# A change to a kernel

A Trainium2 kernel in Tile. Each change is traced through the code before it is run; then its result is given, and at the end why.

## The inputs

From the reference program:

~~~python
D_MODEL = 2048
BATCH = 1
SEQ = 512
DEPTH = 2
HEAD_DIM = 128
N_HEADS_NA = 6
N_HEADS_DIL = 6
N_HEADS_MEM = 4
W_NA = N_HEADS_NA * HEAD_DIM
W_DIL = N_HEADS_DIL * HEAD_DIM
W_MEM = N_HEADS_MEM * HEAD_DIM
MIX_WIDTH = W_NA + W_DIL + W_MEM
IN_SPLITS = (W_NA,) * 4 + (W_DIL,) * 4 + (W_MEM,) * 2
IN_COLS = sum(IN_SPLITS)
N_MEM = 256
GRID_W = 64
NA_WIN_ROWS = 8
NA_WIN_COLS = 16
NA_QCOL_BLOCK = 16
NA_KCOL_BLOCK = 32
DIL_CONFIGS = ((128, 1), (512, 4), (2048, 16))
ROPE_THETA = 10000.0
EPS = 1e-6
NEG = -1e30
SCALE = HEAD_DIM ** -0.5
kernel_name = "hybrid_natten_dilated_memory_encoder"
_drawn_inputs = setup_inputs
def setup_inputs(seed: int = 0) -> dict:
    key = jax.random.key(seed)
    ks = jax.random.split(key, 10)
    f32 = jnp.float32
    x = jax.random.normal(ks[0], (BATCH, SEQ, D_MODEL), f32)
    mem = jax.random.normal(ks[1], (BATCH, N_MEM, D_MODEL), f32)
    norm_g = 1.0 + 0.02 * jax.random.normal(ks[2], (DEPTH, D_MODEL), f32)
    w_in = jax.random.normal(ks[3], (DEPTH, D_MODEL, IN_COLS), f32) * D_MODEL ** -0.5
    na_rpb = 0.02 * jax.random.normal(ks[4], (DEPTH, N_HEADS_NA, 2 * NA_WIN_ROWS - 1, 2 * NA_WIN_COLS - 1), f32)
    mem_norm_g = 1.0 + 0.02 * jax.random.normal(ks[5], (D_MODEL,), f32)
    w_mem_kv = jax.random.normal(ks[6], (DEPTH, D_MODEL, 2 * W_MEM), f32) * D_MODEL ** -0.5
    w_out = jax.random.normal(ks[7], (DEPTH, MIX_WIDTH, D_MODEL), f32) * MIX_WIDTH ** -0.5
    final_g = 1.0 + 0.02 * jax.random.normal(ks[8], (D_MODEL,), f32)
    return {"x": x, "mem": mem, "norm_g": norm_g, "w_in": w_in, "na_rpb": na_rpb,
            "mem_norm_g": mem_norm_g, "w_mem_kv": w_mem_kv, "w_out": w_out, "final_g": final_g}
def setup_inputs(seed=0):
    import zlib
    import numpy as np
    out = dict(_drawn_inputs(seed))
    spreads = {}
    factors = {'norm_g': 8.0, 'na_rpb': 8.0, 'mem_norm_g': 8.0, 'final_g': 2.864}
    for name, (base, spread) in spreads.items():
        noise = np.random.default_rng([zlib.crc32(name.encode()), seed]).standard_normal(out[name].shape)
        drawn = base * np.exp(spread * noise) if base else spread * noise
        out[name] = __import__('jax').numpy.asarray(drawn.astype(out[name].dtype))
    for name, factor in factors.items():
        out[name] = (out[name] * factor).astype(out[name].dtype)
    return out
~~~

## The kernel

This version passes the check below.

~~~python
import math
from contextlib import ExitStack
import concourse.bass as bass
import concourse.tile as tile
from concourse import mybir
from concourse.masks import make_identity
from concourse._compat import with_exitstack
F32 = mybir.dt.float32
F32R = mybir.dt.float32r
I32 = mybir.dt.int32
BF16 = mybir.dt.bfloat16
AF = mybir.ActivationFunctionType
ALU = mybir.AluOpType
AX = mybir.AxisListType
PSUM = bass.MemoryType.PSUM
DRAM = bass.MemoryType.DRAM
P = 128
T = 512
D = 2048
KO = D // P
NL = 2
H_NA, H_DL, H_M = 6, 6, 4
NMEM = 256
SCALE = P ** -0.5
EPS = 1e-6
NEG = -1e30
W_HALF = 1024
AHEAD = 3
W_BUFS = 4
U_BUFS = 62
LAST = 2
NA_TIMES = (5.0, 1.3, 2.5)
DIL_TIMES = (7.0, 1.3, 3.0)
MEM_TIMES = (4.0, 0.7, 3.0)
FIRST_LOADS = (1, 3, 2, 2, 2, 2, 2, 2)
SEQ = (
    [("v", 0)]
    + [(s, h) for h in range(2) for s in ("naq", "nak")]
    + [("mk", h) for h in range(H_M)]
    + [("mv", 0)]
    + [("mq", h) for h in range(H_M)]
    + [(s, h) for h in range(2, 4) for s in ("naq", "nak")]
    + [("v", 1)]
    + [(s, h) for h in range(4, 6) for s in ("naq", "nak")]
    + [(s, h) for h in range(2) for s in ("dlq", "dlk")]
    + [("v", 2)]
    + [(s, h) for h in range(2, 6) for s in ("dlq", "dlk")]
    + [("g", j) for j in range(16)]
    + [("o", j) for j in range(16)]
)
MIX = [("m", h) for h in range(H_M)] + [("na", h) for h in range(H_NA)] + [("dl", h) for h in range(H_DL)]
NA_KB = [(0, 2), (0, 3), (1, 4), (2, 4)]
NA_OFF = [384, 0, 0, 640]
@with_exitstack
def hybrid_kernel(ctx: ExitStack, tc: tile.TileContext, xT, memT, gains, rpbw, wts, cs_tab, dil_tab, na_tab, outT):
    nc = tc.nc
    cpool = ctx.enter_context(tc.tile_pool(name="cpool", bufs=1))
    sb = ctx.enter_context(tc.tile_pool(name="sb", bufs=2))
    ps = ctx.enter_context(tc.tile_pool(name="ps", bufs=1, space=PSUM))
    dpool = ctx.enter_context(tc.tile_pool(name="dpool", bufs=1, space=DRAM))
    uid = [0]
    def nm(s):
        uid[0] += 1
        return f"{s}_{uid[0]}"
    def f32t(tag, bufs, n=T):
        return sb.tile([P, n], F32, tag=tag, bufs=bufs, name=nm(tag))
    def f32rt(tag, bufs, n=T):
        return sb.tile([P, n], F32R, tag=tag, bufs=bufs, name=nm(tag))
    def u32():
        return f32t("u", U_BUFS)
    def u32r():
        return f32rt("u", U_BUFS)
    def tmp(n=T):
        return sb.tile([P, T], F32, tag="tmp", bufs=4, name=nm("tmp"))[:, :n]
    def acc_bank():
        return ps.tile([P, T], F32, tag="acc", bufs=4, name=nm("acc"))
    def sc_bank():
        return ps.tile([P, T], F32, tag="sc", bufs=3, name=nm("sc"))
    def stat():
        return sb.tile([P, 1], F32, tag="stat", bufs=24, name=nm("stat"))
    ident = cpool.tile([P, P], F32, tag="ident", name="ident")
    make_identity(nc, ident)
    ones = cpool.tile([P, P], F32, tag="ones", name="ones")
    nc.gpsimd.memset(ones, 1.0)
    g_sb = cpool.tile([P, 4 * KO], F32, tag="g_sb", name="g_sb")
    nc.sync.dma_start(out=g_sb, in_=gains)
    dil_sb = cpool.tile([P, 7 * P], F32, tag="dil_sb", name="dil_sb")
    namask = cpool.tile([P, 7 * P], F32, tag="namask", name="namask")
    rope_c = cpool.tile([P, T], F32, tag="rope_c", name="rope_c")
    rope_s = cpool.tile([P, T], F32, tag="rope_s", name="rope_s")
    rstd = cpool.tile([P, T], F32, tag="rstd", name="rstd")
    rstd_tok = cpool.tile([P, 4], F32, tag="rstd_tok", name="rstd_tok")
    rstd_m = cpool.tile([P, NMEM], F32, tag="rstd_m", name="rstd_m")
    rstd_mtok = cpool.tile([P, 2], F32, tag="rstd_mtok", name="rstd_mtok")
    ssq = cpool.tile([P, T], F32, tag="ssq", name="ssq")
    xs = dpool.tile([KO, P, T], F32, tag="xs", name="xs")
    stream = []
    for layer in range(NL):
        at = 0
        for key in SEQ:
            tiles = 4 if key[0] in ("v", "mv") else 1
            if layer + 1 < NL or key not in [("o", j) for j in range(KO - LAST, KO)]:
                stream += [(layer, key, at + i // 2, i % 2) for i in range(2 * tiles)]
            at += tiles
    ready = []
    used = [0]
    first_loads = []
    def load_half(layer, at, half, pieces=1):
        raw, hi, lo = f32t("wr", W_BUFS, W_HALF), f32rt("wh", W_BUFS, W_HALF), f32rt("wl", W_BUFS, W_HALF)
        n = W_HALF // pieces
        for c in range(0, W_HALF, n):
            nc.sync.dma_start(out=raw[:, c:c + n], in_=wts[layer, at, :, half * W_HALF + c:half * W_HALF + c + n])
            split(raw[:, c:c + n], hi[:, c:c + n], lo[:, c:c + n])
        return hi, lo
    def next_half(layer, key):
        n = used[0]
        assert stream[n][:2] == (layer, key)
        while len(ready) < min(n + 1 + AHEAD, len(stream)):
            m = len(ready)
            if m < len(FIRST_LOADS):
                for _ in range(FIRST_LOADS[m]):
                    first_loads.pop(0)()
            ready.append(load_half(stream[m][0], stream[m][2], stream[m][3], 2 if m == 0 else 1))
        used[0] += 1
        w, ready[n] = ready[n], None
        return w
    def split(x, hi, lo):
        nc.scalar.copy(hi, x)
        nc.vector.tensor_tensor(lo, x, hi.bitcast(F32), ALU.subtract)
        return hi, lo
    def split_scaled(x, g, hi, lo):
        nc.scalar.activation(hi, x, AF.Copy, scale=g)
        nc.vector.scalar_tensor_tensor(lo, x, g, hi.bitcast(F32), ALU.mult, ALU.subtract)
        return hi, lo
    clock = [0.0]
    steps = []
    def pump():
        while steps and steps[0][0] <= clock[0]:
            steps.pop(0)[1]()
    def flush():
        while steps:
            steps.pop(0)[1]()
    def mm3(out, a, b, start, stop):
        nc.tensor.matmul(out, lhsT=a[0], rhs=b[0], start=start, stop=False)
        nc.tensor.matmul(out, lhsT=a[0], rhs=b[1], start=False, stop=False)
        nc.tensor.matmul(out, lhsT=a[1], rhs=b[0], start=False, stop=stop)
        clock[0] += 3 * out.shape[-1] / 2400.0
    def gemm_t(l, key, act, n=T):
        acc = acc_bank()
        for half in range(2):
            hi, lo = next_half(l, key)
            for k8 in range(8):
                ko = half * 8 + k8
                sl = slice(k8 * P, (k8 + 1) * P)
                mm3(acc[:, :n], (hi[:, sl], lo[:, sl]), act[ko], ko == 0, ko == KO - 1)
                pump()
        return acc
    def gemm_v(l, key, act, ntok, hook=None):
        accs = [acc_bank() for _ in range(ntok)]
        for q in range(8):
            hi, lo = next_half(l, key)
            if hook is not None:
                hook(q)
            for t in range(ntok):
                ts = slice(t * P, (t + 1) * P)
                for kk in range(2):
                    ko = 2 * q + kk
                    sl = slice(kk * 512, (kk + 1) * 512)
                    mm3(accs[t], (act[ko][0][:, ts], act[ko][1][:, ts]), (hi[:, sl], lo[:, sl]),
                        ko == 0, ko == KO - 1)
                    pump()
        return accs
    def add_square(src, first, n=T, acc=None):
        acc = ssq if acc is None else acc
        if first:
            nc.scalar.activation(acc[:, :n], src, AF.Square)
        else:
            sq = tmp(n)
            nc.scalar.activation(sq, src, AF.Square)
            nc.vector.tensor_tensor(acc[:, :n], acc[:, :n], sq, ALU.add)
    def rsqrt(out, src_ps, n):
        a = sb.tile([P, 4], F32, tag="rs", bufs=4, name=nm("rs"))[:, :n]
        nc.vector.tensor_scalar(a, src_ps, 1.0 / D, EPS, ALU.mult, ALU.add)
        u = sb.tile([P, 4], F32, tag="rs", bufs=4, name=nm("rs"))[:, :n]
        nc.vector.tensor_single_scalar(u.bitcast(I32), a.bitcast(I32), 1, op=ALU.logical_shift_right)
        nc.vector.tensor_scalar(out.bitcast(I32), u.bitcast(I32), -1.0, 1597463007.0, ALU.mult, ALU.add)
        for _ in range(3):
            nc.vector.tensor_tensor(u, out, out, ALU.mult)
            nc.vector.scalar_tensor_tensor(u, u, -0.5, a, ALU.mult, ALU.mult)
            nc.vector.scalar_tensor_tensor(out, u, 1.5, out, ALU.add, ALU.mult)
    def rms_scales(bc, tok, n, *accs):
        nt = n // P
        pt = sc_bank()
        for t in range(nt):
            for i, acc in enumerate(accs):
                nc.tensor.matmul(pt[:, t:t + 1], lhsT=acc[:, t * P:(t + 1) * P], rhs=ones[:, 0:1],
                                 start=i == 0, stop=i == len(accs) - 1)
        rsqrt(tok, pt[:, :nt], nt)
        pb = sc_bank()
        for t in range(nt):
            dg = sb.tile([P, P], F32, tag="dg", bufs=2, name=nm("dg"))
            nc.vector.tensor_scalar(dg, ident, tok[:, t:t + 1], None, ALU.mult)
            nc.tensor.matmul(pb[:, t * P:(t + 1) * P], lhsT=ones, rhs=dg, start=True, stop=True)
        if bc is not None:
            nc.scalar.copy(bc, pb[:, :n])
        return pb
    def attend(q, score, v, order, first, gap, wait):
        out = u32()
        probs, pts, bank = {}, {}, []
        def scores(qt):
            probs[qt] = score(qt)
        def transposes(n):
            tr = sc_bank()
            qs = order[n][1]
            w = len(qs) * P
            for i, (qt, col) in enumerate(qs):
                nc.tensor.transpose(tr[:, i * P:(i + 1) * P], probs[qt][:, col:col + P], ident)
            clock[0] += len(qs) * 0.107
            pts[n] = split(tr[:, :w], f32rt("pth", 2)[:, :w], f32rt("ptl", 2)[:, :w])
        def values(n):
            kt, qs = order[n]
            if n == 0:
                bank.append(ps.tile([P, T], F32, tag="pv", bufs=1, name=nm("pv")))
            c0 = qs[0][0] * P
            mm3(bank[0][:, c0:c0 + len(qs) * P], v[kt], pts.pop(n), n == 0, n == len(order) - 1)
            if n == len(order) - 1:
                nc.scalar.copy(out, bank[0])
        at = clock[0] + first
        for qt in range(4):
            steps.append((at, lambda qt=qt: scores(qt)))
            at += gap
        at += wait
        for n in range(len(order) + 1):
            if n < len(order):
                steps.append((at, lambda n=n: transposes(n)))
            if n > 0:
                steps.append((at, lambda n=n - 1: values(n)))
            at += 2 * gap
        steps.sort(key=lambda s: s[0])
        return out
    def softmax(s, w, neg_max, scale, src):
        l = stat()
        nc.scalar.activation(s[:, :w], src, AF.Exp, bias=neg_max, scale=scale, accum_out=l)
        r = stat()
        nc.vector.reciprocal(r, l)
        nc.vector.tensor_scalar(s[:, :w], s[:, :w], r, None, ALU.mult)
        return s
    def biased_scores(q, k, qt, k0, k1, bias):
        w = k1 - k0
        sc = sc_bank()
        qs = slice(qt * P, (qt + 1) * P)
        mm3(sc[:, :w], (q[0][:, qs], q[1][:, qs]), (k[0][:, k0:k1], k[1][:, k0:k1]), True, True)
        s = f32t("p", 4)
        neg_max = stat()
        nc.vector.tensor_tensor_reduce(out=s[:, :w], in0=sc[:, :w], in1=bias, scale=-1.0, scalar=3e38,
                                       op0=ALU.add, op1=ALU.min, accum_out=neg_max)
        return softmax(s, w, neg_max, -1.0, s[:, :w])
    def na_head(l, h, q, k, v):
        e = sb.tile([P, 384], F32, tag="e", bufs=2, name=nm("e"))
        nc.sync.dma_start(out=e, in_=rpbw[l, h])
        nab = sb.tile([P, 7 * P], F32, tag="nab", bufs=1, name=nm("nab"))
        ev = e.rearrange("p (r u c) -> p u r c", r=8, u=3)
        def score(cb):
            if cb == 0:
                for off, b0, nb in ((0, 0, 3), (384, 1, 2), (640, 0, 2)):
                    o = nab[:, off:off + nb * P].rearrange("p (u r c) -> p u r c", u=nb, r=8)
                    m = namask[:, off:off + nb * P].rearrange("p (u r c) -> p u r c", u=nb, r=8)
                    nc.gpsimd.tensor_tensor(o, ev[:, b0:b0 + nb], m, ALU.add)
            k0, k1 = NA_KB[cb]
            w = (k1 - k0) * P
            return biased_scores(q, k, cb, k0 * P, k1 * P, nab[:, NA_OFF[cb]:NA_OFF[cb] + w])
        order = []
        for kt in (0, 3, 1, 2):
            order.append((kt, [(cb, (kt - NA_KB[cb][0]) * P) for cb in range(4) if NA_KB[cb][0] <= kt < NA_KB[cb][1]]))
        return attend(q, score, v, order, *NA_TIMES)
    def dil_head(q, k, v):
        def score(qt):
            return biased_scores(q, k, qt, 0, T, dil_sb[:, (3 - qt) * P:(7 - qt) * P])
        return attend(q, score, v, [(kt, [(qt, kt * P) for qt in range(4)]) for kt in range(4)], *DIL_TIMES)
    def mem_head(q, mk, v):
        def score(qt):
            sc = sc_bank()
            qs = slice(qt * P, (qt + 1) * P)
            mm3(sc[:, :NMEM], (q[0][:, qs], q[1][:, qs]), mk, True, True)
            neg_max = stat()
            nc.vector.tensor_reduce(neg_max, sc[:, :NMEM], AX.X, ALU.max, negate=True)
            return softmax(f32t("p", 4), NMEM, neg_max, 1.0, sc[:, :NMEM])
        return attend(q, score, v, [(kt, [(qt, kt * P) for qt in range(4)]) for kt in range(2)], *MEM_TIMES)
    def act_tile(l, ko, x):
        return split_scaled(x, g_sb[:, l * KO + ko:l * KO + ko + 1], u32r(), u32r())
    xraw = []
    def load_x():
        x = f32t("p", 4)
        nc.sync.dma_start(out=x, in_=xT[len(xraw)])
        xraw.append(x)
    first_loads += [load_x] * KO
    act = []
    for l in range(NL):
        mem = []
        macc = sb.tile([P, NMEM], F32, tag="e", bufs=2, name=nm("macc")) if l == 0 else None
        def memory_tile():
            raw = u32()
            k2 = len(mem) // 2
            nc.sync.dma_start(out=raw.rearrange("p (k n) -> p k n", k=2),
                              in_=memT[2 * k2:2 * k2 + 2].rearrange("k p n -> p k n"))
            hi, lo = u32r(), u32r()
            for i in range(2):
                ko, c = 2 * k2 + i, slice(i * NMEM, (i + 1) * NMEM)
                mem.append(split_scaled(raw[:, c], g_sb[:, 2 * KO + ko:2 * KO + ko + 1], hi[:, c], lo[:, c]))
                if l == 0:
                    add_square(raw[:, c], ko == 0, NMEM, macc)
        def beside_first(q):
            if l == 0:
                for ko in range(len(act), min(2 * q + 4, KO)):
                    x = xraw[ko]
                    act.append(act_tile(0, ko, x))
                    add_square(x, ko == 0)
            if q == (6 if l == 0 else 1):
                rms_scales(rstd, rstd_tok, T, ssq)
        def qk_tile(key, scale):
            acc = gemm_t(l, key, act)
            t = u32()
            nc.vector.scalar_tensor_tensor(t, acc, scale, rstd, ALU.mult, ALU.mult)
            return split(t, u32r(), u32r())
        def rope_tile(key, scale):
            acc = gemm_t(l, key, act)
            t, u = u32(), tmp()
            nc.vector.scalar_tensor_tensor(t, acc, scale, rope_c, ALU.mult, ALU.mult)
            nc.vector.scalar_tensor_tensor(u[64:], acc[:64], scale, rope_s[:64], ALU.mult, ALU.mult)
            nc.vector.scalar_tensor_tensor(u[:64], acc[64:], scale, rope_s[64:], ALU.mult, ALU.mult)
            nc.vector.tensor_tensor(t, t, u, ALU.add)
            return split(t, u32r(), u32r())
        def v_split(accs, scales):
            out = []
            for t, acc in enumerate(accs):
                out.append(split_scaled(acc, scales[:, t:t + 1], u32r(), u32r()))
            return out
        def head_v(v, i):
            return [(hi[:, i * P:(i + 1) * P], lo[:, i * P:(i + 1) * P]) for hi, lo in v]
        def memory_heads():
            if l == 0:
                rms_scales(rstd_m, rstd_mtok, NMEM, macc)
            mk = []
            for h in range(H_M):
                if h % 2 == 0:
                    hi, lo = u32r(), u32r()
                t = tmp(NMEM)
                c = slice((h % 2) * NMEM, (h % 2 + 1) * NMEM)
                acc = gemm_t(l, ("mk", h), mem, NMEM)
                nc.vector.tensor_tensor(t, acc[:, :NMEM], rstd_m, ALU.mult)
                mk.append(split(t, hi[:, c], lo[:, c]))
            mv = v_split(gemm_v(l, ("mv", 0), mem, 2), rstd_mtok)
            for h in range(H_M):
                o["m", h] = mem_head(qk_tile(("mq", h), SCALE), mk[h], head_v(mv, h))
        o = {}
        for n in range(H_NA + H_DL):
            if n % 4 == 0:
                v = v_split(gemm_v(l, ("v", n // 4), act, 4, beside_first if n == 0 else None), rstd_tok)
                if n == 0:
                    if l == 0:
                        nc.sync.dma_start(out=namask, in_=na_tab)
                        nc.sync.dma_start(out=dil_sb, in_=dil_tab)
                    nc.sync.dma_start(out=rope_c, in_=cs_tab[0])
                    nc.sync.dma_start(out=rope_s, in_=cs_tab[1])
                    nc.gpsimd.tensor_tensor(rope_c, rope_c, rstd, ALU.mult)
                    nc.gpsimd.tensor_tensor(rope_s, rope_s, rstd, ALU.mult)
            if n == 2:
                memory_heads()
            if n < H_NA:
                q = qk_tile(("naq", n), SCALE)
                k = qk_tile(("nak", n), 1.0)
                for _ in range(4 if n < 2 else 0):
                    memory_tile()
                o["na", n] = na_head(l, n, q, k, head_v(v, n % 4))
            else:
                q = rope_tile(("dlq", n - H_NA), SCALE)
                k = rope_tile(("dlk", n - H_NA), 1.0)
                o["dl", n - H_NA] = dil_head(q, k, head_v(v, n % 4))
        mix = []
        for j, head in enumerate(MIX):
            acc = gemm_t(l, ("g", j), act)
            z, e = tmp(), tmp()
            nc.vector.tensor_tensor(z, acc, rstd, ALU.mult)
            nc.scalar.activation(e, z, AF.Exp, scale=-1.0)
            nc.vector.tensor_scalar(e, e, 1.0, None, ALU.add)
            nc.vector.reciprocal(e, e)
            y = o[head]
            nc.vector.tensor_tensor(y, y, z, ALU.mult)
            nc.vector.tensor_tensor(y, y, e, ALU.mult)
            mix.append(split(y, u32r(), u32r()))
        assert not steps
        act = []
        out = []
        for j in range(KO if l + 1 < NL else KO - LAST):
            old = f32t("p", 4)
            nc.sync.dma_start(out=old, in_=xT[j] if l == 0 else xs[j])
            acc = gemm_t(l, ("o", j), mix)
            x = u32()
            nc.vector.tensor_tensor(x, acc, old, ALU.add)
            add_square(x, j == 0)
            if l + 1 < NL:
                nc.sync.dma_start(out=xs[j], in_=x)
                act.append(act_tile(l + 1, j, x))
            else:
                nc.scalar.activation(x, x, AF.Copy, scale=g_sb[:, 3 * KO + j:3 * KO + j + 1])
                out.append(x)
    cols = range(KO - LAST, KO)
    olds, ws = [], []
    for j in cols:
        old = f32t("p", 4)
        nc.sync.dma_start(out=old, in_=xs[j])
        olds.append(old)
        ws.append([])
        for c in range(4):
            raw = u32()
            nc.sync.dma_start(out=raw, in_=wts[NL - 1, 80 - KO + j, :, c * T:(c + 1) * T])
            ws[-1].append(split(raw, u32r(), u32r()))
        out.append(u32())
    n = T // 2
    spans = [slice(0, n), slice(n, T)]
    squares = [[ssq[:, ts]] for ts in spans]
    def project(half, i):
        ts, j = spans[half], cols[i]
        acc = acc_bank()
        for ko in range(KO):
            w, sl = ws[i][ko // 4], slice(ko % 4 * P, (ko % 4 + 1) * P)
            mm3(acc[:, :n], (w[0][:, sl], w[1][:, sl]), (mix[ko][0][:, ts], mix[ko][1][:, ts]), ko == 0, ko == KO - 1)
        x = out[j][:, ts]
        nc.vector.tensor_tensor(x, acc[:, :n], olds[i][:, ts], ALU.add)
        sq = tmp(n)
        nc.scalar.activation(sq, x, AF.Square)
        squares[half].append(sq)
        nc.scalar.activation(x, x, AF.Copy, scale=g_sb[:, 3 * KO + j:3 * KO + j + 1])
    def scales(half):
        return rms_scales(None, rstd_tok[:, 2 * half:2 * half + 2], n, *squares[half])
    def finish(half, bc):
        ts = spans[half]
        for j, x in enumerate(out):
            nc.vector.tensor_tensor(x[:, ts], x[:, ts], bc[:, :n], ALU.mult)
            queue = nc.sync if j % 2 == 0 else nc.scalar
            queue.dma_start(out=outT[j][:, ts], in_=x[:, ts])
    project(0, 0)
    project(0, 1)
    project(1, 0)
    bc = scales(0)
    project(1, 1)
    finish(0, bc)
    finish(1, scales(1))
ROWS, GRID_W, CB = 8, 64, 16
def _tables(np):
    tok = np.arange(T).reshape(ROWS, 4, CB).transpose(1, 0, 2).reshape(T)
    half = P // 2
    inv = np.power(np.float32(10000.0), -np.arange(half, dtype=np.float32) / np.float32(half)).astype(np.float32)
    ang = tok.astype(np.float32)[None, :] * inv[:, None]
    cos, sin = np.cos(ang).astype(np.float32), np.sin(ang).astype(np.float32)
    cs = np.stack([np.concatenate([cos, cos]), np.concatenate([sin, -sin])])
    r, c = np.divmod(np.arange(P), CB)
    dlt = ((r[None, None] - r[:, None, None]) * GRID_W + (np.arange(7)[None, :, None] - 3) * CB
           + c[None, None] - c[:, None, None])
    n = (np.abs(dlt) <= 64).astype(int) + ((dlt % 4 == 0) & (np.abs(dlt) <= 256)) + (dlt % 16 == 0)
    dil = np.array([NEG, 0.0, math.log(2.0), math.log(3.0)], np.float32)[n].reshape(P, 7 * P)
    na = []
    for cb, blocks in ((1, (0, 1, 2)), (0, (0, 1)), (3, (2, 3))):
        col = cb * CB + c
        start = np.clip(col - CB // 2, 0, GRID_W - CB)
        for kb in blocks:
            kc = kb * CB + c
            ok = (kc[None] >= start[:, None]) & (kc[None] < start[:, None] + CB)
            na.append(np.where(ok, 0.0, NEG).astype(np.float32))
    return tok, cs, dil, np.concatenate(na, axis=1)
def _layout(np, i):
    tok, cs, dil, na = _tables(np)
    w_in, w_kv, w_out = (np.asarray(i[k], np.float32) for k in ("w_in", "w_mem_kv", "w_out"))
    start = {}
    at = 0
    for name, width in zip(("naq", "nak", "nav", "nag", "dlq", "dlk", "dlv", "dlg", "mq", "mg"),
                           (768,) * 8 + (512,) * 2):
        start[name] = at
        at += width
    wts = np.empty((NL, 80, P, D), np.float32)
    for l in range(NL):
        at = 0
        vcols = np.concatenate([w_in[l][:, start["nav"]:start["nav"] + 768],
                                w_in[l][:, start["dlv"]:start["dlv"] + 768]], axis=1)
        rows = np.concatenate([np.arange(P) + {"m": 12, "na": 0, "dl": 6}[s] * P + h * P for s, h in MIX])
        for s, j in SEQ:
            if s in ("v", "mv"):
                a = w_kv[l][:, 512:] if s == "mv" else vcols[:, j * 512:(j + 1) * 512]
                wts[l, at:at + 4] = a.reshape(4, 4, P, 512).transpose(0, 2, 1, 3).reshape(4, P, D)
                at += 4
                continue
            if s == "mk":
                a = w_kv[l][:, j * P:(j + 1) * P]
            elif s == "o":
                a = w_out[l][rows, j * P:(j + 1) * P]
            elif s == "g":
                head, h = MIX[j]
                c0 = start[head + "g"] + h * P if head != "m" else start["mg"] + h * P
                a = w_in[l][:, c0:c0 + P]
            else:
                a = w_in[l][:, start[s] + j * P:start[s] + (j + 1) * P]
            wts[l, at] = a.reshape(KO, P, P).transpose(1, 0, 2).reshape(P, D)
            at += 1
    gains = np.concatenate([np.asarray(g, np.float32).reshape(KO, P).T for g in
                            (i["norm_g"][0], i["norm_g"][1], i["mem_norm_g"], i["final_g"])], axis=1)
    pad = np.pad(np.asarray(i["na_rpb"], np.float32), ((0, 0), (0, 0), (0, 0), (16, 16)))
    rpbw = np.stack([pad[:, :, 7 - r:15 - r, 15 - c:63 - c] for r in range(ROWS) for c in range(CB)],
                    axis=2).reshape(NL, H_NA, P, ROWS * 48)
    return {
        "xT": np.ascontiguousarray(np.asarray(i["x"], np.float32)[0][tok].T).reshape(KO, P, T),
        "memT": np.ascontiguousarray(np.asarray(i["mem"], np.float32)[0].T).reshape(KO, P, NMEM),
        "gains": np.ascontiguousarray(gains),
        "rpbw": np.ascontiguousarray(rpbw),
        "wts": wts,
        "cs": np.ascontiguousarray(cs),
        "dil": np.ascontiguousarray(dil),
        "na": np.ascontiguousarray(na),
    }, tok
def kernel(**inputs):
    import numpy as np
    import concourse.bacc as bacc
    from concourse.bass_utils import run_bass_kernel_spmd
    arrays, tok = _layout(np, inputs)
    nc = bacc.Bacc("TRN2", target_bir_lowering=False, num_devices=1, dynamic_dma_scratch_size=1024)
    feeds, args = {}, []
    for name, a in arrays.items():
        feeds[f"in_{name}"] = a
        args.append(nc.dram_tensor(f"in_{name}", a.shape, F32, kind="ExternalInput").ap())
    args.append(nc.dram_tensor("outT", (KO, P, T), F32, kind="ExternalOutput").ap())
    with tile.TileContext(nc) as tc:
        hybrid_kernel(tc, *args)
    r = run_bass_kernel_spmd(nc, [feeds], core_ids=[0])
    got = np.asarray(r.results[0]["outT"]).reshape(D, T)
    out = np.empty((1, T, D), np.float32)
    out[0, tok] = got.T
    return out
~~~

## The check

Each version is built for the chip and then run in the instruction-level simulator with its race detector on. The run must end, and the outputs must be finite and agree with the reference within bounds. A version can fail by a data race, a semaphore race, a deadlock, NaN or inf, wrong values, a read of memory that it has not written, or a refusal by the build. The simulator fills memory that was never written with NaN and refuses most reads of bytes that still belong to an earlier tile. Tile gives a tile its slot at its first write; tiles of one tag take their slots in the order in which the code first writes them, while other ready work may be reordered; a deadlock over slots is found when the kernel is built. The race detector takes semaphore waits and drains, with what follows from them, as order. Queue order serves between TensorE's matmuls and transposes, except in the row-tile case below; on another engine it does not order a compute instruction's write after an earlier compute instruction's read, whatever the distance. It also counts as data races, when nothing orders them, two engines on one PSUM bank and 32-partition quadrant, reads included; two matmuls from different row tiles of one tiling mode into one bank and quadrant; and two Pool instructions in which different Q7 cores both read or both write the same 16 partitions, the cores being counted from each operand's start partition. A wait on an engine's compute instruction covers its earlier compute instructions. Most reads of SBUF or PSUM bytes last written under another tensor's name are refused, padding included.

## Change 1, to the kernel above

~~~diff
--- before.py
+++ after.py
@@ -35,11 +35,10 @@
 FIRST_LOADS = (1, 3, 2, 2, 2, 2, 2, 2)
 SEQ = (
     [("v", 0)]
-    + [(s, h) for h in range(2) for s in ("naq", "nak")]
+    + [(s, h) for h in range(4) for s in ("naq", "nak")]
+    + [("mv", 0)]
     + [("mk", h) for h in range(H_M)]
-    + [("mv", 0)]
     + [("mq", h) for h in range(H_M)]
-    + [(s, h) for h in range(2, 4) for s in ("naq", "nak")]
     + [("v", 1)]
     + [(s, h) for h in range(4, 6) for s in ("naq", "nak")]
     + [(s, h) for h in range(2) for s in ("dlq", "dlk")]
@@ -48,6 +47,9 @@
     + [("g", j) for j in range(16)]
     + [("o", j) for j in range(16)]
 )
+WPOS = {}
+for _key in SEQ:
+    WPOS[_key] = sum(4 if s in ("v", "mv") else 1 for s, _ in SEQ[:len(WPOS)])
 MIX = [("m", h) for h in range(H_M)] + [("na", h) for h in range(H_NA)] + [("dl", h) for h in range(H_DL)]
 NA_KB = [(0, 2), (0, 3), (1, 4), (2, 4)]
 NA_OFF = [384, 0, 0, 640]
@@ -182,8 +184,7 @@
         a = sb.tile([P, 4], F32, tag="rs", bufs=4, name=nm("rs"))[:, :n]
         nc.vector.tensor_scalar(a, src_ps, 1.0 / D, EPS, ALU.mult, ALU.add)
         u = sb.tile([P, 4], F32, tag="rs", bufs=4, name=nm("rs"))[:, :n]
-        nc.vector.tensor_single_scalar(u.bitcast(I32), a.bitcast(I32), 1, op=ALU.logical_shift_right)
-        nc.vector.tensor_scalar(out.bitcast(I32), u.bitcast(I32), -1.0, 1597463007.0, ALU.mult, ALU.add)
+        nc.vector.tensor_scalar(out.bitcast(I32), a.bitcast(I32), -0.5, 1597463007.0, ALU.mult, ALU.add)
         for _ in range(3):
             nc.vector.tensor_tensor(u, out, out, ALU.mult)
             nc.vector.scalar_tensor_tensor(u, u, -0.5, a, ALU.mult, ALU.mult)
@@ -205,8 +206,7 @@
             nc.scalar.copy(bc, pb[:, :n])
         return pb
     def attend(q, score, v, order, first, gap, wait):
-        out = u32()
-        probs, pts, bank = {}, {}, []
+        out, probs, pts, bank = [], {}, {}, []
         def scores(qt):
             probs[qt] = score(qt)
         def transposes(n):
@@ -220,11 +220,12 @@
         def values(n):
             kt, qs = order[n]
             if n == 0:
+                out.append(u32())
                 bank.append(ps.tile([P, T], F32, tag="pv", bufs=1, name=nm("pv")))
             c0 = qs[0][0] * P
             mm3(bank[0][:, c0:c0 + len(qs) * P], v[kt], pts.pop(n), n == 0, n == len(order) - 1)
             if n == len(order) - 1:
-                nc.scalar.copy(out, bank[0])
+                nc.scalar.copy(out[0], bank[0])
         at = clock[0] + first
         for qt in range(4):
             steps.append((at, lambda qt=qt: scores(qt)))
@@ -294,6 +295,7 @@
         nc.sync.dma_start(out=x, in_=xT[len(xraw)])
         xraw.append(x)
     first_loads += [load_x] * KO
+    cols_at = {KO - LAST - 5: KO - LAST, KO - LAST - 3: KO - LAST + 1}
     act = []
     for l in range(NL):
         mem = []
@@ -317,14 +319,19 @@
                     add_square(x, ko == 0)
             if q == (6 if l == 0 else 1):
                 rms_scales(rstd, rstd_tok, T, ssq)
+        def beside_mv(q):
+            for _ in range(2 if q in (2, 3) else 0):
+                memory_tile()
+            if q == 6 and l == 0:
+                rms_scales(rstd_m, rstd_mtok, NMEM, macc)
         def qk_tile(key, scale):
             acc = gemm_t(l, key, act)
-            t = u32()
+            t = tmp()
             nc.vector.scalar_tensor_tensor(t, acc, scale, rstd, ALU.mult, ALU.mult)
             return split(t, u32r(), u32r())
         def rope_tile(key, scale):
             acc = gemm_t(l, key, act)
-            t, u = u32(), tmp()
+            t, u = tmp(), tmp()
             nc.vector.scalar_tensor_tensor(t, acc, scale, rope_c, ALU.mult, ALU.mult)
             nc.vector.scalar_tensor_tensor(u[64:], acc[:64], scale, rope_s[:64], ALU.mult, ALU.mult)
             nc.vector.scalar_tensor_tensor(u[:64], acc[64:], scale, rope_s[64:], ALU.mult, ALU.mult)
@@ -338,8 +345,7 @@
         def head_v(v, i):
             return [(hi[:, i * P:(i + 1) * P], lo[:, i * P:(i + 1) * P]) for hi, lo in v]
         def memory_heads():
-            if l == 0:
-                rms_scales(rstd_m, rstd_mtok, NMEM, macc)
+            mv = v_split(gemm_v(l, ("mv", 0), mem, 2, beside_mv), rstd_mtok)
             mk = []
             for h in range(H_M):
                 if h % 2 == 0:
@@ -349,11 +355,12 @@
                 acc = gemm_t(l, ("mk", h), mem, NMEM)
                 nc.vector.tensor_tensor(t, acc[:, :NMEM], rstd_m, ALU.mult)
                 mk.append(split(t, hi[:, c], lo[:, c]))
-            mv = v_split(gemm_v(l, ("mv", 0), mem, 2), rstd_mtok)
             for h in range(H_M):
                 o["m", h] = mem_head(qk_tile(("mq", h), SCALE), mk[h], head_v(mv, h))
         o = {}
         for n in range(H_NA + H_DL):
+            if n == 4:
+                memory_heads()
             if n % 4 == 0:
                 v = v_split(gemm_v(l, ("v", n // 4), act, 4, beside_first if n == 0 else None), rstd_tok)
                 if n == 0:
@@ -364,13 +371,11 @@
                     nc.sync.dma_start(out=rope_s, in_=cs_tab[1])
                     nc.gpsimd.tensor_tensor(rope_c, rope_c, rstd, ALU.mult)
                     nc.gpsimd.tensor_tensor(rope_s, rope_s, rstd, ALU.mult)
-            if n == 2:
-                memory_heads()
+            for _ in range(4 if n == 3 else 0):
+                memory_tile()
             if n < H_NA:
                 q = qk_tile(("naq", n), SCALE)
                 k = qk_tile(("nak", n), 1.0)
-                for _ in range(4 if n < 2 else 0):
-                    memory_tile()
                 o["na", n] = na_head(l, n, q, k, head_v(v, n % 4))
             else:
                 q = rope_tile(("dlq", n - H_NA), SCALE)
@@ -384,14 +389,24 @@
             nc.scalar.activation(e, z, AF.Exp, scale=-1.0)
             nc.vector.tensor_scalar(e, e, 1.0, None, ALU.add)
             nc.vector.reciprocal(e, e)
-            y = o[head]
+            y, = o[head]
             nc.vector.tensor_tensor(y, y, z, ALU.mult)
             nc.vector.tensor_tensor(y, y, e, ALU.mult)
             mix.append(split(y, u32r(), u32r()))
         assert not steps
         act = []
         out = []
+        olds, ws = {}, {}
         for j in range(KO if l + 1 < NL else KO - LAST):
+            if l + 1 == NL and j in cols_at:
+                i = cols_at[j]
+                olds[i] = u32()
+                nc.sync.dma_start(out=olds[i], in_=xs[i])
+                ws[i] = []
+                for c in range(4):
+                    raw = u32()
+                    nc.sync.dma_start(out=raw, in_=wts[l, WPOS["o", i], :, c * T:(c + 1) * T])
+                    ws[i].append(split(raw, u32r(), u32r()))
             old = f32t("p", 4)
             nc.sync.dma_start(out=old, in_=xT[j] if l == 0 else xs[j])
             acc = gemm_t(l, ("o", j), mix)
@@ -405,28 +420,18 @@
                 nc.scalar.activation(x, x, AF.Copy, scale=g_sb[:, 3 * KO + j:3 * KO + j + 1])
                 out.append(x)
     cols = range(KO - LAST, KO)
-    olds, ws = [], []
-    for j in cols:
-        old = f32t("p", 4)
-        nc.sync.dma_start(out=old, in_=xs[j])
-        olds.append(old)
-        ws.append([])
-        for c in range(4):
-            raw = u32()
-            nc.sync.dma_start(out=raw, in_=wts[NL - 1, 80 - KO + j, :, c * T:(c + 1) * T])
-            ws[-1].append(split(raw, u32r(), u32r()))
-        out.append(u32())
+    out += [u32() for _ in cols]
     n = T // 2
     spans = [slice(0, n), slice(n, T)]
     squares = [[ssq[:, ts]] for ts in spans]
-    def project(half, i):
-        ts, j = spans[half], cols[i]
+    def project(half, j):
+        ts = spans[half]
         acc = acc_bank()
         for ko in range(KO):
-            w, sl = ws[i][ko // 4], slice(ko % 4 * P, (ko % 4 + 1) * P)
+            w, sl = ws[j][ko // 4], slice(ko % 4 * P, (ko % 4 + 1) * P)
             mm3(acc[:, :n], (w[0][:, sl], w[1][:, sl]), (mix[ko][0][:, ts], mix[ko][1][:, ts]), ko == 0, ko == KO - 1)
         x = out[j][:, ts]
-        nc.vector.tensor_tensor(x, acc[:, :n], olds[i][:, ts], ALU.add)
+        nc.vector.tensor_tensor(x, acc[:, :n], olds[j][:, ts], ALU.add)
         sq = tmp(n)
         nc.scalar.activation(sq, x, AF.Square)
         squares[half].append(sq)
@@ -435,15 +440,16 @@
         return rms_scales(None, rstd_tok[:, 2 * half:2 * half + 2], n, *squares[half])
     def finish(half, bc):
         ts = spans[half]
-        for j, x in enumerate(out):
-            nc.vector.tensor_tensor(x[:, ts], x[:, ts], bc[:, :n], ALU.mult)
-            queue = nc.sync if j % 2 == 0 else nc.scalar
-            queue.dma_start(out=outT[j][:, ts], in_=x[:, ts])
-    project(0, 0)
-    project(0, 1)
-    project(1, 0)
+        for j0 in range(0, KO, 4):
+            y = f32t("wr", W_BUFS, W_HALF).rearrange("p (j n) -> p j n", j=4)
+            for j in range(4):
+                nc.vector.tensor_tensor(y[:, j], out[j0 + j][:, ts], bc[:, :n], ALU.mult)
+            nc.sync.dma_start(out=outT[j0:j0 + 4, :, ts].rearrange("j p n -> p j n"), in_=y)
+    project(0, cols[0])
+    project(0, cols[1])
+    project(1, cols[0])
     bc = scales(0)
-    project(1, 1)
+    project(1, cols[1])
     finish(0, bc)
     finish(1, scales(1))
 ROWS, GRID_W, CB = 8, 64, 16
~~~

### Trace

**Step 1. Hunks, in order.**
- `SEQ`: `naq`/`nak` 0-3, then `mv`, `mk`, `mq`, then `("v", 1)`. New `WPOS` table.
- `rsqrt`: one op computes `-0.5*bits + magic`. The shift is gone.
- `attend`: `out` becomes a list, filled in `values(0)`.
- `cols_at`, `beside_mv`: memory tiles and `rstd_m` move beside the `mv` gemm.
- `qk_tile`, `rope_tile`: `t` moves from tag `u` to tag `tmp`.
- `memory_heads` runs at `n == 4`, with `mv` first. Four memory tiles are made at `n == 3`.
- The gate reads `y, = o[head]`.
- Last layer: `olds` (now tag `u`) and `ws` are loaded inside the `o` loop, at j = 9 and j = 11.
- Tail: `out += [u32() ...]`, `project` takes j, and `finish` batches four tiles through tag `wr`.

**Step 2. Weight stream.** Does each `next_half` meet its key? The calls run v0, naq/nak 0-3, then at n = 4 `mv`, four `mk`, four `mq`, then v1. That is the new `SEQ`, so `assert stream[n][:2] == (layer, key)` holds. For `WPOS`, the right side is evaluated before insertion, so `len(WPOS)` is the key's index. Before the `o` keys stand v 12, mv 4, na 12, mk 4, mq 4, dl 12 and g 16, which is 64. `WPOS["o", 14]` is 78, equal to the old `80 - KO + 14`.

**Step 3. `rsqrt`.** Is `u` read unwritten? Its first use is now the write `tensor_tensor(u, out, out, ...)`. The Vector engine computes in fp32, so the int32 bits near 1e9 round to about 64 units, as in the old arithmetic. Three Newton steps absorb that. The values stay sound.

**Step 4. Memory tiles.** At n = 3 four tiles give `mem` entries 0-7. In `gemm_v`, q = 0..3 read ko 0..7. The hook adds 8-11 at q = 2 and 12-15 at q = 3. q = 4 reads 8 and 9, and q = 7 reads 14 and 15. `act[ko]` is indexed lazily on the same list, so every entry exists. `macc` is complete after q = 3 and read at q = 6. `rstd_mtok` is written there, before `v_split`, and layer 1 reuses it.
Tag `e` has two slots: e0, e1, e2, macc, e3. macc takes e1's slot, long since read. e3 takes e2's, whose reader `score(0)` is traced 5 µs into `naq` 3. No cycle there.

**Step 5. Banks and head order.** `pv` has one slot. An NA head's first values come at 5 + 5.2 + 2.5 + 2.6 = 15.3 µs and its last at 23.1. The next NA head is at least 20.5 µs later, so its first values come at 35.8. Memory heads have values at 11.2 and 12.6, spaced over 10.2 apart. `y, = o[head]` finds one element, since `dl` 5 finishes at 25.6 µs and its gate is the sixteenth gemm.

**Step 6. `u` slots in the middle.** `U_BUFS` is still 62. During `mk`: act 32, mem 16, four NA outputs, mv 4, mk 4, which makes 60. At the q = 3 hook: act 32, v 8, mem 16, q/k 4 and up to 3 outputs, 63 plus a raw tile. That exceeds 62, but q/k are released by the score matmuls of head 3. Those need no `u` slot and may go ahead as ready work. It waits without closing a cycle.

**Step 7. `u` slots in the last `o` loop.** `cols_at` is {9: 14, 11: 15}. Live `u` tiles in layer 1:
- `mix`: 16 pairs, 32. `project` reads all of them.
- `out`: one `x` per j, kept until `finish`.
- per column: `olds[i] = u32()` 1, plus `ws[i]` 4 pairs = 8, so 9.

At j = 9: 32 + 9 + 9 = 50 after the loads. After x9 and x10: 52. At j = 11, before c = 3 of column 15: 32 + 11 + 9 + 1 + 6 = 59. Then raw 60, hi 61, lo 62, and raw is released, leaving 61. x11 makes 62. At j = 12, `x = u32()` is the 63rd.

**Step 8. Can anything free a slot for x12?** First the passing version, since it too exceeds 62. There `olds` were tag `p`, all fourteen `x` were written first, and mix 32 + out 14 + ws 14 + raw + hi = 62 left the last `lo` waiting. At that point gemm banks 12 and 13 were already drained by their `x` writes. `project(0,0)`, `project(0,1)` (started, stalled on the missing lo) and `project(1,0)` fit in the four `acc` banks. `project(1,0)` completes the reads of `ws[0]`, and eight tiles come free. So that count is consistent with passing.

Now the changed version with x12 blocked:
- `acc` banks are taken in code order: gemm 12, gemm 13, `project(0,14)`, `project(0,15)`. That is all four (`bufs=4`).
- gemm 12's bank is released only by `tensor_tensor(x, acc, old, ALU.add)`, whose output is x12, which has no slot.
- gemm 13's bank waits for x13, a later tile of the same tag.
- `project(0,14)` and `project(0,15)` drain into `out[14]` and `out[15]`, also later `u` tiles.
- `project(1,14)`, the last reader of `ws[14]`, needs a fifth bank. `project(1,15)`, the last reader of `ws[15]` and `mix`, comes after it.
- `olds[14]` and `olds[15]` are read by the second-half adds, after those matmuls.
- x0 to x11 are read in `finish`, which needs `bc` from `scales(0)`, hence the squares of `out[14]`.

All 62 holders wait on x12, and x12 waits on one of them. Reordering other ready work does not help. The act tiles of layer 1 ended with the gate gemms and are already excluded.

**Step 9. Remaining places.** Tag `tmp` with 4 slots: rope uses two briefly, and the tail holds at most four squares. In `finish`, `y` is [P, 4, 256] = 1024 elements, the `wr` shape. Each of its parts is written before the DMA, and the DRAM side has the matching `p j n` order. SBUF totals do not grow.

**Step 10. Weighing.** The cycle of Step 8 does not depend on timing: 32 + 12 + 18 = 62 held, the 63rd needed, and four `acc` banks in front of the only releasing matmuls. No refusal of an operand or read of unwritten data was found before it. The forecast is that the build reports a deadlock over slots of tag `u` at x12 of the last layer.

Verdict before the run: it deadlocks (chance of passing: 4 in 100).

### Result

The version deadlocked.

~~~text
DeadlockException: Deadlock detected!
Tile u_2848_14178 (needed by I-14179, InstTensorTensor from kernel.py::414) is waiting for a slot of tag 'u' of pool 'sb' (bufs=62); all of that tag's slots are held by u_2517_12093, u_2518_12094, u_2542_12217, u_2543_12218, u_2553_12290, u_2554_12291, u_2564_12363, u_2565_12364, u_2575_12436, u_2576_12437, u_2586_12509, u_2587_12510, u_2597_12582, u_2598_12583, u_2608_12655, u_2609_12656, u_2619_12728, u_2620_12729, u_2630_12801, u_2631_12802, u_2641_12874, u_2642_12875, u_2652_12947, u_2653_12948, u_2663_13020, u_2664_13021, u_2674_13093, u_2675_13094, u_2685_13166, u_2686_13167, u_2696_1323 [cut]
Tile acc_2860_14349 (needed by I-14350, InstMatmult from kernel.py::146) is waiting for a slot of tag 'acc' of pool 'ps' (bufs=4); all of that tag's slots are held by acc_2844_14123, acc_2851_14186, acc_2856_14243, acc_2858_14296.
If the tiles on a line above must be live at the same time, raise bufs= for their tag or give some of them another tag.
  line 536, in kernel: with tile.TileContext(nc) as tc:
~~~

## Trying a fix

Steps 7 and 8 found this: `u_2848_14178` is x12, whose `InstTensorTensor` needs a 63rd slot beside 62 holders; `acc_2860_14349` is the fifth bank, for `project(1, 14)`, behind four held ones. Moving `olds` to tag `u` took the two decisive slots.

~~~diff
--- before.py
+++ after.py
@@ -401,5 +401,5 @@
             if l + 1 == NL and j in cols_at:
                 i = cols_at[j]
-                olds[i] = u32()
+                olds[i] = f32t("p", 4)
                 nc.sync.dma_start(out=olds[i], in_=xs[i])
                 ws[i] = []
~~~

Mix 32, `ws` 16 and x0 to x13 make exactly 62. With gemm 12 and 13 drained, the first three projections have banks; `project(1, 14)` then ends the reads of `ws[14]`, freeing eight slots for `out[14]` and `out[15]`. In tag `p`, two `olds` stay and two slots rotate for `old`. SBUF does not grow. The remaining risk is a fault in the new tail, such as the batched store, which the deadlock hid. Chance of passing: 88 in 100.

The patched version passed the check.

The run confirms that returning `olds` to tag `p` removes the deadlock, and that nothing hidden behind it fails the check; the patched version was not run on a chip. The patch cures the fault for the check and keeps the preload of both columns. It gives up only the move of `olds` to tag `u`: from j = 11, `old` rotates through two `p` slots. `out[14]` and `out[15]` still wait for `ws[14]`.

## Why change 1 failed

A tile may wait for a slot only if some holder's last use can run without that tile. Here the last reads of `mix`, `ws` and `olds` stood behind PSUM banks that only the waiting output and later tiles of its tag could drain, and `finish`, the last reader of x0 to x11, needs `bc` and so those later tiles. The rule comes from the slot counts and the message.

Before the change, the columns were loaded after all fourteen `x` were written, with `olds` in `p`, so those banks were already drained.

On a chip. The build stops while the instructions are being ordered, so no program exists and nothing reaches a chip.

The trace in hindsight. The forecast was right. Step 8 decided it, on the count from Step 7, and both steps hold: the message confirms the blocked `u` slot and the blocked `acc` slot. The failing version never ran, so its result did not settle Step 3 on `rsqrt` or the new output DMA of Step 9; the patched version keeps both and passes. Step 6's count of 63 plus a raw tile did not stop the build, as that step held. The trace named no second fault, and the patched run showed none.

To carry over. When a change moves the first writes of tiles ahead of outputs that share their tag, or puts more tiles into that tag, count the live tiles at each later output. Where the count exceeds the slots, check that the last use of some holder can still run once that output blocks, with every other resource it needs, such as a PSUM bank.
